# Start-up of the hybrid attention and retention block: constant loads moved to the sync queue, gain semaphore split, first x-tile transposes reordered

A Trainium2 kernel in raw Bass, reviewed for correctness before it was run.

## The reference

~~~python
import jax, jax.numpy as jnp
from jax import lax
import numpy as np
D_MODEL = 1024
BATCH = 1
SEQ = 2048
DEPTH = 1
CHUNK = 64
EXPAND = 2
D_MIX = EXPAND * D_MODEL
D_ATTN = D_MIX // 2
D_RET = D_MIX - D_ATTN
ATT_HEAD_DIM = 64
ATT_HEADS = D_ATTN // ATT_HEAD_DIM
ATT_KV_HEADS = 4
ATT_GROUP = ATT_HEADS // ATT_KV_HEADS
WINDOW = 128
WINDOW_CHUNKS = WINDOW // CHUNK
RET_HEADS = 8
RET_V_DIM = D_RET // RET_HEADS
RET_QK_DIM = RET_V_DIM // 2
EPS = 1e-6
SPLIT_SIZES = (
    D_ATTN,
    ATT_KV_HEADS * ATT_HEAD_DIM,
    ATT_KV_HEADS * ATT_HEAD_DIM,
    D_ATTN,
    RET_HEADS * RET_QK_DIM,
    RET_HEADS * RET_QK_DIM,
    D_RET,
    D_RET,
)
D_IN_PROJ = sum(SPLIT_SIZES)
SPLIT_POINTS = tuple(sum(SPLIT_SIZES[:i + 1]) for i in range(len(SPLIT_SIZES) - 1))
kernel_name = "hybrid_swa_retention_block"
def rms_norm(x, g):
    xf = x.astype(jnp.float32)
    y = xf * lax.rsqrt(jnp.mean(xf * xf, axis=-1, keepdims=True) + EPS) * g.astype(jnp.float32)
    return y.astype(x.dtype)
def window_attention(q, k, v, q_gain, k_gain, sinks):
    b, s = q.shape[0], q.shape[1]
    nc = s // CHUNK
    wc = WINDOW_CHUNKS * CHUNK
    q = rms_norm(q, q_gain)
    k = rms_norm(k, k_gain)
    qb = q.reshape(b, nc, CHUNK, ATT_KV_HEADS, ATT_GROUP, ATT_HEAD_DIM)
    def band(t):
        t = t.reshape(b, nc, CHUNK, ATT_KV_HEADS, ATT_HEAD_DIM)
        tp = jnp.pad(t, ((0, 0), (WINDOW_CHUNKS - 1, 0), (0, 0), (0, 0), (0, 0)))
        return jnp.concatenate([tp[:, i:i + nc] for i in range(WINDOW_CHUNKS)], axis=2)
    kb, vb = band(k), band(v)
    scale = ATT_HEAD_DIM ** -0.5
    scores = jnp.einsum('bnqhgd,bnkhd->bnhgqk', qb, kb).astype(jnp.float32) * scale
    slopes = 2.0 ** (-8.0 * (jnp.arange(ATT_HEADS, dtype=jnp.float32) + 1.0) / ATT_HEADS)
    qi = jnp.arange(CHUNK, dtype=jnp.float32)[:, None] + float((WINDOW_CHUNKS - 1) * CHUNK)
    ki = jnp.arange(wc, dtype=jnp.float32)[None, :]
    dist = jnp.abs(qi - ki)
    bias = -slopes.reshape(ATT_KV_HEADS, ATT_GROUP)[:, :, None, None] * dist
    key_pos = (jnp.arange(nc)[:, None] * CHUNK + jnp.arange(wc)[None, :]
               - (WINDOW_CHUNKS - 1) * CHUNK)
    valid = (key_pos >= 0)[None, :, None, None, None, :]
    scores = jnp.where(valid, scores + bias, -1e30)
    sink = sinks.astype(jnp.float32).reshape(ATT_KV_HEADS, ATT_GROUP)[None, None, :, :, None, None]
    m = jnp.maximum(jnp.max(scores, axis=-1, keepdims=True), sink)
    e = jnp.exp(scores - m)
    p = e / (jnp.sum(e, axis=-1, keepdims=True) + jnp.exp(sink - m))
    out = jnp.einsum('bnhgqk,bnkhd->bnqhgd', p.astype(vb.dtype), vb)
    return out.reshape(b, s, D_ATTN)
def retention(q, k, v, gn_gain):
    b, s = q.shape[0], q.shape[1]
    nc = s // CHUNK
    f32 = jnp.float32
    log_g = jnp.log1p(-(2.0 ** (-5.0 - jnp.arange(RET_HEADS, dtype=f32))))
    qc = q.astype(f32).reshape(b, nc, CHUNK, RET_HEADS, RET_QK_DIM)
    kc = k.astype(f32).reshape(b, nc, CHUNK, RET_HEADS, RET_QK_DIM) * (RET_QK_DIM ** -0.5)
    vc = v.astype(f32).reshape(b, nc, CHUNK, RET_HEADS, RET_V_DIM)
    idx = jnp.arange(CHUNK, dtype=f32)
    dmat = jnp.exp(log_g[:, None, None] * jnp.abs(idx[:, None] - idx[None, :]))
    a = jnp.einsum('bnihd,bnjhd->bnhij', qc, kc) * dmat
    intra = jnp.einsum('bnhij,bnjhe->bnihe', a, vc)
    wk = jnp.exp(log_g[None, :] * (CHUNK - 1.0 - idx)[:, None])
    summ = jnp.einsum('bnjhd,jh,bnjhe->nbhde', kc, wk, vc)
    g_chunk = jnp.exp(log_g * CHUNK)[None, :, None, None]
    def step(r, s_i):
        return g_chunk * r + s_i, r
    r0 = jnp.zeros((b, RET_HEADS, RET_QK_DIM, RET_V_DIM), f32)
    _, r_prev = lax.scan(step, r0, summ)
    wq = jnp.exp(log_g[None, :] * (idx + 1.0)[:, None])
    cross = jnp.einsum('bnihd,ih,nbhde->bnihe', qc, wq, r_prev)
    o = (intra + cross).reshape(b, s, RET_HEADS, RET_V_DIM)
    mu = jnp.mean(o, axis=-1, keepdims=True)
    var = jnp.mean(jnp.square(o - mu), axis=-1, keepdims=True)
    o = (o - mu) * lax.rsqrt(var + EPS)
    o = o.reshape(b, s, D_RET) * gn_gain.astype(f32)
    return o.astype(q.dtype)
def setup_inputs(seed: int = 0) -> dict:
    key = jax.random.key(seed)
    ks = jax.random.split(key, 8)
    f32 = jnp.float32
    x = jax.random.normal(ks[0], (BATCH, SEQ, D_MODEL), f32)
    norm_gain = 1.0 + 0.02 * jax.random.normal(ks[1], (D_MODEL,), f32)
    w_in = jax.random.normal(ks[2], (D_MODEL, D_IN_PROJ), f32) * D_MODEL ** -0.5
    q_norm_gain = 1.0 + 0.02 * jax.random.normal(ks[3], (ATT_HEAD_DIM,), f32)
    k_norm_gain = 1.0 + 0.02 * jax.random.normal(ks[4], (ATT_HEAD_DIM,), f32)
    sink_logits = 0.5 * jax.random.normal(ks[5], (ATT_HEADS,), f32)
    ret_norm_gain = 1.0 + 0.02 * jax.random.normal(ks[6], (D_RET,), f32)
    w_out = jax.random.normal(ks[7], (D_MIX, D_MODEL), f32) * D_MIX ** -0.5
    return {"x": x, "norm_gain": norm_gain, "w_in": w_in, "q_norm_gain": q_norm_gain,
            "k_norm_gain": k_norm_gain, "sink_logits": sink_logits,
            "ret_norm_gain": ret_norm_gain, "w_out": w_out}
def reference(x, norm_gain, w_in, q_norm_gain, k_norm_gain, sink_logits, ret_norm_gain, w_out):
    b, s, _ = x.shape
    for _layer in range(DEPTH):
        h = rms_norm(x, norm_gain)
        proj = jnp.einsum('bsd,de->bse', h, w_in)
        aq, ak, av, ag, rq, rk, rv, rg = jnp.split(proj, SPLIT_POINTS, axis=-1)
        attn = window_attention(
            aq.reshape(b, s, ATT_HEADS, ATT_HEAD_DIM),
            ak.reshape(b, s, ATT_KV_HEADS, ATT_HEAD_DIM),
            av.reshape(b, s, ATT_KV_HEADS, ATT_HEAD_DIM),
            q_norm_gain, k_norm_gain, sink_logits)
        ret = retention(
            rq.reshape(b, s, RET_HEADS, RET_QK_DIM),
            rk.reshape(b, s, RET_HEADS, RET_QK_DIM),
            rv.reshape(b, s, RET_HEADS, RET_V_DIM),
            ret_norm_gain)
        mixed = jnp.concatenate([attn * jax.nn.silu(ag), ret * jax.nn.silu(rg)], axis=-1)
        x = x + jnp.einsum('bse,ed->bsd', mixed, w_out).astype(x.dtype)
    return x
_drawn_inputs = setup_inputs
def setup_inputs(seed=0):
    import zlib
    import numpy as np
    out = dict(_drawn_inputs(seed))
    spreads = {}
    factors = {'norm_gain': 3.077,
     'q_norm_gain': 8.0,
     'k_norm_gain': 8.0,
     'sink_logits': 8.0,
     'ret_norm_gain': 7.063}
    for name, (base, spread) in spreads.items():
        noise = np.random.default_rng([zlib.crc32(name.encode()), seed]).standard_normal(out[name].shape)
        drawn = base * np.exp(spread * noise) if base else spread * noise
        out[name] = __import__('jax').numpy.asarray(drawn.astype(out[name].dtype))
    for name, factor in factors.items():
        out[name] = (out[name] * factor).astype(out[name].dtype)
    return out
~~~

## The kernel before

This version passed the check below.

Parts that the change does not touch are left out, as marked.

~~~python
from contextlib import ExitStack
import concourse.bass as bass
from concourse import mybir
F32 = mybir.dt.float32
F32R = mybir.dt.float32r
ALU = mybir.AluOpType
ACT = mybir.ActivationFunctionType
AX = mybir.AxisListType
P = 128
SEQ, DM = 2048, 1024
CHUNK = 64
HD = 64
HEADS, KVH = 16, 4
RET_HEADS, RV = 8, 128
EPS = 1e-6
BLK = 512
NB = SEQ // BLK
NT = BLK // P
KT = DM // P
NU = KVH
C_AQ, C_AK, C_AV, C_AG, C_RQ, C_RK, C_RV, C_RG = 0, 1024, 1280, 1536, 2560, 3072, 3584, 4608
D_ATTN = 1024
J_QKV, J_AG, J_RQ, J_RK, J_RVG, J_OUT, JOBS = 0, 4, 6, 7, 8, 12, 20
W_SUBS = 8
W_PANELS = 4
W_WIDTH = [384, 512, 512, 512]
W_DMAS = [3, 3, 2, 1]
STEPS = {
# ... lines 29 to 36 left out
X_STEPS = {15: 0, 16: 1, 19: 2, 20: 3}
STAGES = 4
CREDIT_JOB, CREDIT_ACC, CREDIT_SAVE, CREDIT_UPD, CREDIT_WL, CREDIT_STORE = JOBS, 2 * NT, 1, NT, 32, 64
def nth(n, per_unit, j):
    return n * per_unit + (j + 1)
def build(nc, x, norm_gain, w_in, q_gain, k_gain, sinks, ret_gain, w_out, c_bias0, c_bias, c_ret, c_ident, out):
# ... lines 43 to 45 left out
    with ExitStack() as ctx:
        def sb(name, shape, dt=F32):
            return ctx.enter_context(nc.sbuf_tensor(name, shape, dt))
        def pb(name):
            return ctx.enter_context(nc.psum_tensor(name, [P, 512], F32))
        def sem(name):
            return ctx.enter_context(nc.semaphore(name))
# ... lines 53 to 68 left out
        kHL = sb("kHL", [P, 2, CHUNK + BLK], F32R)
        vodd = sb("vodd", [P, NT, 2, HD], F32R)
        veven = sb("veven", [P, NT, 2, HD], F32R)
        kcar = sb("kcar", [P, NU, 2, CHUNK], F32R)
        vcar = sb("vcar", [P, NU, 2, HD], F32R)
        pTH, pTL = sb("pTH", [P, 512], F32R), sb("pTL", [P, 512], F32R)
        mixr = sb("mixr", [P, 2, P])
# ... lines 76 to 82 left out
        kr = sb("kr", [P, BLK])
        rv = sb("rv", [P, 2, 2, 2, RV], F32R)
        gg = sb("gg", [P, 3, 2 * RV])
        kwr, kwH, kwL = sb("kwr", [P, P]), sb("kwH", [P, P], F32R), sb("kwL", [P, P], F32R)
        amr, aH, aL = sb("amr", [P, 2 * P]), sb("aH", [P, 2 * P], F32R), sb("aL", [P, 2 * P], F32R)
        rst = sb("rst", [P, NU, RV])
        rcur, rHL = sb("rcur", [P, RV]), sb("rHL", [P, 2, RV], F32R)
        oraw, mr = sb("oraw", [P, 2, RV]), sb("mr", [P, 2, RV])
        st, mv, ve, grs = sb("st", [P, 2, 6]), sb("mv", [P, 2, 2]), sb("ve", [P, 2]), sb("grs", [P, 2])
        cret = sb("cret", [P, 513])
        cD, cwq, cwk, cg = cret[:, 0:256], cret[:, 256:384], cret[:, 384:512], cret[:, 512:513]
        gain = sb("gain", [P, 2 * RV])
        ident = sb("ident", [P, P])
        ngain = sb("ngain", [P, KT])
        qkg = sb("qkg", [P, 2])
        xss, xms, xr = sb("xss", [P, 1]), sb("xms", [P, 1]), sb("xr", [P, 1])
        jb = [pb("jb0"), pb("jb1")]
        tr, ptb, ob, ab = pb("tr"), pb("ptb"), pb("ob"), pb("ab")
        s2 = ctx.enter_context(nc.psum_tensor("s2", [P, 1024], F32))
        sbk, ro = s2[:, 0:512], s2[:, 512:1024]
        s_parts = s2[:, :].rearrange("p (c r h k) -> p c r h k", c=2, r=2, h=2)
        names = """s_ident s_gains s_mhalf s_zero s_x0 s_x1 s_first0 s_first1 s_first2 s_first3 s_xsq s_xms s_xr s_xn s_xT s_xH s_xL s_accin s_store
            s_w0 s_w1 s_w2 s_w3 s_wh s_wl s_job s_cattn s_cret s_raw s_sq s_voh s_ms s_rstd s_qn s_tq s_tqh s_tql
            s_s s_x s_nm s_exp s_pn s_pt s_pth s_ptl s_pv s_obc s_mixr s_mixh s_mixl s_agt s_gate
            s_qpr s_rqh s_rql s_rkh s_rkl s_rvt s_rvg s_kw s_kwh s_kwl s_a s_am s_ah s_al
            s_i s_rupd s_oh s_oc s_ggm s_rh s_rl s_rcur s_var s_grs s_mr s_mt s_mth s_mtl s_acc s_nsink s_carin s_carry
            s_dve""".split()
        S = {name: sem(name) for name in names}
        s_x = [S["s_x0"], S["s_x1"]]
        s_first = [S["s_first0"], S["s_first1"], S["s_first2"], S["s_first3"]]
        s_w = [S["s_w0"], S["s_w1"], S["s_w2"], S["s_w3"]]
        ro_parts = ro[:, :].rearrange("p (a h e) -> p a h e", a=2, h=2)
        xbanks = ((ptb, ob), (sbk, ab))
        block = ctx.enter_context(nc.Block())
        @block.sync
        def _(sp):
            def panel(n, u, p, chunks=range(4)):
                for c in chunks:
                    sp.wait_ge(S["s_wl"], nth(n, 32, 8 * (p - 1) + 2 * c + 1) + CREDIT_WL)
                    dst, done = stage[:, c], s_w[c]
                    if p < 3:
                        strips = (((0, 256, C_AQ), (256, 64, C_AK), (320, 64, C_AV)),
                                  ((0, 256, C_AG), (256, 128, C_RQ), (384, 128, C_RK)),
                                  ((0, 256, C_RV), (256, 256, C_RG)))[p]
                        for at, w, col in strips:
                            sp.dma_start(dst[:, :, at:at + w],
                                         w_in_v[:, 2 * c:2 * c + 2, bass.ds(u * w + col, w)]).then_inc(done, 16)
                    else:
                        base = (c % 2) * KT
                        sp.dma_start(dst[:, :, :], w_out_v[:, bass.ds(u * 2 + base, 2),
                                                           (c // 2) * 512:(c // 2 + 1) * 512]).then_inc(done, 16)
            def x_tile(b, t):
                if t >= 2:
                    sp.wait_ge(S["s_xT"], nth(b, 4, t - 2))
                else:
                    sp.wait_ge(S[("s_tq", "s_pt")[t]], b * NU * NT)
                sp.dma_start(xbuf[t % 2], x[0, bass.ds(b * BLK + t * P, P), :]).then_inc(s_x[t % 2], 16)
            def rest(b, u, first=False, x_next=False):
                n = b * NU + u
                sp.wait_ge(S["s_carry"], n + 1)
                sp.dma_start(bias[:, 0:256], c_bias0[b, u]).then_inc(S["s_cattn"], 16)
                sp.dma_start(bias[:, 256:512], c_bias[u]).then_inc(S["s_cattn"], 16)
                for a in range(2):
                    sp.dma_start(sink[a * 64:a * 64 + 64, :],
                                 sinks_v[a, bass.ds(u * 2, 2)].partition_broadcast(64),
                                 allow_slow_non_contiguous=True).then_inc(S["s_cattn"], 16)
                sp.wait_ge(S["s_var"], 4 * n + CREDIT_UPD)
                sp.wait_ge(S["s_ggm"], 4 * n + CREDIT_UPD)
                sp.dma_start(cret[:, :], c_ret[u]).then_inc(S["s_cret"], 16)
                sp.dma_start(gain[:, :], ret_gain[bass.ds(u * 256, 256)].partition_broadcast(P)).then_inc(S["s_cret"], 16)
                panel(n, u, 1)
                if first:
                    sp.wait_ge(S["s_store"], 64 * b + 64)
                    sp.wait_ge(S["s_xn"], NT)
                    sp.dma_start(acc[:, :, :], x[0, bass.ds(b * BLK, BLK), :].rearrange("(t p) d -> p t d", p=P)
                                 ).then_inc(S["s_accin"], 16)
                panel(n, u, 2)
                if x_next:
                    x_tile(b + 1, 0)
                panel(n, u, 3)
            def store(b):
                for t in range(NT):
                    sp.wait_ge(S["s_acc"], b * 32 + (24 + 2 * (t + 1) + CREDIT_ACC))
                    sp.dma_start(out[0, bass.ds(b * BLK + t * P, P), :], acc[:, t]).then_inc(S["s_store"], 16)
            def units(b, x_next):
                rest(b, 0, first=True)
                panel(b * NU + 1, 1, 0)
                with sp.Fori(1, NU - 1) as u:
                    rest(b, u)
                    panel(b * NU + u + 1, u + 1, 0)
                rest(b, NU - 1, x_next=x_next)
            for t in range(NT):
                sp.dma_start(acc[:, t], x[0, t * P:(t + 1) * P, :]).then_inc(s_first[t], 16)
                panel(0, 0, 0, (t,))
            with sp.Fori(0, NB - 1) as b:
                units(b, True)
                x_tile(b + 1, 1)
                panel((b + 1) * NU, 0, 0)
                x_tile(b + 1, 2)
                x_tile(b + 1, 3)
                store(b)
            units(NB - 1, False)
            store(NB - 1)
            sp.wait_ge(S["s_store"], 64 * (NB + 1))
        @block.gpsimd
        def _(pool):
            pool.memset(mhalf[:, :], -0.5).then_inc(S["s_mhalf"], 1)
            pool.sem_inc(S["s_wl"], CREDIT_WL)
            pool.sem_inc(S["s_ggm"], CREDIT_UPD)
            pool.wait_ge(S["s_mhalf"], 1)
            def wl(n, p, subs):
                for s in subs:
                    pool.wait_ge(S["s_wh"], nth(n, 32, 8 * p + s))
                    w = W_WIDTH[p]
                    pool.tensor_tensor(wL[p % 2][:, s, 0:w], stage[:, s // 2, s % 2, 0:w],
                                       wH[p % 2][:, s, 0:w].bitcast(F32), ALU.subtract).then_inc(S["s_wl"], 1)
# ... lines 199 to 201 left out
            def rql(n):
                pool.wait_ge(S["s_wl"], nth(n, 32, 21) + CREDIT_WL)
                pool.wait_ge(S["s_rqh"], nth(n, 1, 0))
                for a in range(2):
                    rows = slice(a * 64, a * 64 + 64)
                    pool.tensor_tensor(rqL[rows, a], th[rows, :], rqH[rows, a].bitcast(F32), ALU.subtract
                                       ).then_inc(S["s_rql"], 1)
                    pool.wait_ge(S["s_rql"], nth(n, 2, a))
# ... lines 210 to 212 left out
            def mixl(n, t):
                pool.wait_ge(S["s_mixh"], nth(n, 4, t))
                cols = slice(t * P, (t + 1) * P)
                pool.tensor_tensor(mxL[:, 0:2, cols], mixr[:, :, :], mxH[:, 0:2, cols].bitcast(F32), ALU.subtract
                                   ).then_inc(S["s_mixl"], 1)
# ... lines 218 to 225 left out
            def xpow(b, t):
                pool.wait_ge(S["s_xms"], nth(b, 4, t))
                pool.tensor_tensor(xr[:, :], xms[:, :], mhalf[:, 0:1], ALU.pow).then_inc(S["s_xr"], 1)
            def unit(b, u, nxt, x_next):
                n = b * NU + u
# ... lines 231 to 233 left out
                rpow(n, 3); wl(n, 2, range(6)); rql(n)
                wl(n, 2, (6, 7)); rkl(n); mixl(n, 0); wl(n, 3, (0, 1)); mixl(n, 1); ggm(n, 0)
                wl(n, 3, (2, 3)); ggm(n, 1); wl(n, 3, (4, 5)); gpow(n, 0); mixl(n, 2); ggm(n, 2)
                wl(n, 3, (6, 7)); ggm(n, 3)
                x = lambda t: xpow(b + 1, t) if x_next else None
                w = lambda *subs: wl(n + 1, 0, subs) if nxt else None
                gpow(n, 1); mixl(n, 3); x(0)
                gpow(n, 2); x(1); w(0, 1)
                gpow(n, 3); w(2, 3); w(4, 5); x(2); w(6, 7); x(3)
            for t in range(NT):
                xpow(0, t)
                wl(0, 0, (2 * t, 2 * t + 1))
            with pool.Fori(0, NB - 1) as b:
                with pool.Fori(0, NU - 1) as u:
                    unit(b, u, True, False)
                unit(b, NU - 1, True, True)
            with pool.Fori(0, NU - 1) as u:
                unit(NB - 1, u, True, False)
            unit(NB - 1, NU - 1, False, False)
        @block.scalar
        def _(act):
            act.dma_start(ident[:, :], c_ident).then_inc(S["s_ident"], 16)
            act.dma_start(ngain[:, :], norm_gain.rearrange("(k p) -> p k", p=P), allow_slow_non_contiguous=True
                          ).then_inc(S["s_gains"], 16)
            for half in range(2):
                rows = slice(half * HD, half * HD + HD)
                act.dma_start(qkg[rows, 0:1], q_gain.rearrange("(d o) -> d o", o=1)).then_inc(S["s_gains"], 16)
                act.dma_start(qkg[rows, 1:2], k_gain.rearrange("(d o) -> d o", o=1)).then_inc(S["s_gains"], 16)
            def wh(n, p, subs):
                for s in subs:
                    c = s // 2
                    if s == subs[0]:
                        last = {0: J_OUT - 1 - JOBS, 1: JOBS - 1 - JOBS, 2: J_AG - 1, 3: J_RK}[p]
                        act.wait_ge(S["s_job"], nth(n, JOBS, last) + CREDIT_JOB)
                    if s % 2 == 0 or s == subs[0]:
                        done = sum(W_DMAS[:p + 1])
                        act.wait_ge(s_w[c], n * (16 * sum(W_DMAS)) + 16 * done)
                    w = W_WIDTH[p]
                    act.activation(wH[p % 2][:, s, 0:w], stage[:, c, s % 2, 0:w], ACT.Copy).then_inc(S["s_wh"], 1)
            def qkv(n, t):
                act.wait_ge(S["s_job"], nth(n, JOBS, J_QKV + t) + CREDIT_JOB)
                if t >= 2:
                    act.wait_ge(S["s_qn"], nth(n, 4, t - 2))
                act.activation(raw[:, t % 2], jb[t % 2][:, 0:384], ACT.Copy).then_inc(S["s_raw"], 1)
                act.wait_ge(S["s_raw"], nth(n, 4, t))
                if t >= 1:
                    act.wait_ge(S["s_ms"], nth(n, 4, t - 1))
                act.activation(th[:, 0:320], raw[:, t % 2, 0:320], ACT.Square).then_inc(S["s_sq"], 1)
                act.activation(vodd[:, t, 0], raw[:, t % 2, 320:384], ACT.Copy).then_inc(S["s_voh"], 1)
            def tqh(n, t):
                act.wait_ge(S["s_tq"], nth(n, 4, t))
                for a in range(2):
                    rows = slice(a * 64, a * 64 + 64)
                    act.activation(qS[rows, t, :, a * 64:a * 64 + 64],
                                   tr[rows, 0:256].rearrange("p (c q) -> p c q", q=64), ACT.Copy, scale=qkg[rows, 0:1])
                act.activation(kHL[:, 0, CHUNK + t * P:CHUNK + (t + 1) * P], tr[:, 256:384], ACT.Copy,
                               scale=qkg[:, 1:2]).then_inc(S["s_tqh"], 1)
            def ag(n, i):
                act.wait_ge(S["s_job"], nth(n, JOBS, J_AG + i) + CREDIT_JOB)
# ... lines 293 to 308 left out
            def rqh(n):
                act.wait_ge(S["s_qpr"], nth(n, 1, 0))
                for a in range(2):
                    rows = slice(a * 64, a * 64 + 64)
                    i = act.activation(rqH[rows, a], th[rows, :], ACT.Copy)
                i.then_inc(S["s_rqh"], 1)
            def rk(n):
# ... lines 316 to 358 left out
            def xsq(b, t, first=False):
# ... lines 360 to 363 left out
                if t >= 1:
                    act.wait_ge(S["s_xms"], nth(b, 4, t - 1))
                elif not first:
                    act.wait_ge(S["s_mixr"], b * NU * NT)
                act.activation(gate[:, :], acc[:, t] if first else xbuf[t % 2], ACT.Square, accum_out=xss[:, :]).then_inc(S["s_xsq"], 1)
            def xh(b, t):
                act.wait_ge(S["s_xT"], nth(b, 4, t))
                for h in range(2):
                    for k in range(4):
                        i = act.activation(hTH[:, 4 * h + k, t * P:(t + 1) * P], xbanks[t % 2][h][:, k * P:(k + 1) * P],
                                           ACT.Copy, scale=ngain[:, 4 * h + k:4 * h + k + 1])
                    i.then_inc(S["s_xH"], 1)
            def unit(b, u, nxt, x_next):
                n = b * NU + u
                x = lambda f, t: f(b + 1, t) if x_next else None
                w = lambda *subs: wh(n + 1, 0, list(subs)) if nxt else None
                qkv(n, 0); wh(n, 1, [0, 1, 2])
                qkv(n, 1); wh(n, 1, [3, 4, 5])
                tqh(n, 0); qkv(n, 2); wh(n, 1, [6, 7])
                tqh(n, 1); qkv(n, 3); wh(n, 2, [0, 1])
                tqh(n, 2); rh(n, 0); ag(n, 0); wh(n, 2, [2, 3]); exps(n, 0)
                tqh(n, 3); ag(n, 1); wh(n, 2, [4, 5]); exps(n, 1)
                pth(n, 0); rqh(n); wh(n, 2, [6, 7]); exps(n, 2)
                pth(n, 1); rk(n); obcopy(n, 0); mixh(n, 0); wh(n, 3, [0, 1]); exps(n, 3)
                pth(n, 2); rvg(n, 0); kwh_ah(n, 0); obcopy(n, 1); mixh(n, 1); wh(n, 3, [2, 3])
                rvg(n, 1); rh(n, 1); kwh_ah(n, 1); obcopy(n, 2); ocopy(n, 0); mixh(n, 2); wh(n, 3, [4, 5])
                pth(n, 3); rvg(n, 2); rh(n, 2); kwh_ah(n, 2); ocopy(n, 1); wh(n, 3, [6, 7])
                rvg(n, 3); mth(n, 0); obcopy(n, 3); mixh(n, 3)
                x(xsq, 0); rh(n, 3); kwh_ah(n, 3); ocopy(n, 2); x(xsq, 1)
                mth(n, 1); w(0, 1)
                ocopy(n, 3); w(2, 3); x(xh, 0); mth(n, 2)
                x(xh, 1); w(4, 5); x(xsq, 2); w(6, 7); mth(n, 3)
                x(xsq, 3); x(xh, 2)
                x(xh, 3)
            for t in range(NT):
                xsq(0, t, first=True)
                if t == 1:
                    act.wait_ge(S["s_gains"], 80)
                wh(0, 0, [2 * t, 2 * t + 1])
                if t >= 1:
                    xh(0, t - 1)
            xh(0, NT - 1)
            with act.Fori(0, NB - 1) as b:
                with act.Fori(0, NU - 1) as u:
                    unit(b, u, True, False)
                unit(b, NU - 1, True, True)
            with act.Fori(0, NU - 1) as u:
                unit(NB - 1, u, True, False)
            unit(NB - 1, NU - 1, False, False)
        @block.vector
        def _(v):
            UNIT_LINKS = 44
            link_at = [0, 0]
            def link(ins):
                ins.then_inc(S["s_dve"], 1)
                link_at[0] += 1
                v.wait_ge(S["s_dve"], link_at[1] + link_at[0])
            def sub(out, a, h):
                return v.tensor_tensor(out, a, h.bitcast(F32), ALU.subtract)
            v.memset(rst[:, :, :], 0.0).then_inc(S["s_zero"], 1)
            v.memset(rqH[:, :, :].bitcast(F32), 0.0).then_inc(S["s_zero"], 1)
            v.memset(rqL[:, :, :].bitcast(F32), 0.0).then_inc(S["s_zero"], 1)
            v.memset(kcar[:, :, :, :].bitcast(F32), 0.0).then_inc(S["s_zero"], 1)
            v.memset(vcar[:, :, :, :].bitcast(F32), 0.0).then_inc(S["s_zero"], 1)
            v.sem_inc(S["s_acc"], CREDIT_ACC)
            v.sem_inc(S["s_carry"], CREDIT_SAVE)
            v.sem_inc(S["s_rupd"], CREDIT_UPD)
            v.sem_inc(S["s_var"], CREDIT_UPD)
            v.sem_inc(S["s_store"], CREDIT_STORE)
            v.wait_ge(S["s_zero"], 5)
            v.wait_ge(S["s_gains"], 80)
            def carry_in(n, u):
                v.wait_ge(S["s_carry"], n + 1)
                v.wait_ge(S["s_rupd"], 4 * n + CREDIT_UPD)
                v.wait_ge(S["s_cattn"], 64 * n + 64)
                v.tensor_scalar(nsink[:, :], sink[:, :], -1.0, None, ALU.mult).then_inc(S["s_nsink"], 1)
                v.tensor_copy(kHL[:, :, 0:CHUNK], kcar[:, bass.ds(u, 1)].rearrange("p o h c -> p (o h) c").bitcast(F32))
                v.tensor_copy(veven[0:64, 0], vcar[0:64, bass.ds(u, 1)].rearrange("p o h c -> p (o h) c").bitcast(F32)
                              ).then_inc(S["s_carin"], 1)
                v.tensor_copy(rcur[:, :], rst[:, bass.ds(u, 1)].rearrange("p o c -> p (o c)")).then_inc(S["s_rcur"], 1)
            def qkv(n, u, t):
                v.wait_ge(S["s_sq"], nth(n, 4, t))
                link(v.tensor_reduce(ss[:, :], th[:, 0:320].rearrange("p (h d) -> p h d", d=HD), AX.X, ALU.add))
                v.tensor_scalar(ms[:, :], ss[:, :], 1.0 / HD, EPS, ALU.mult, ALU.add).then_inc(S["s_ms"], 1)
                v.wait_ge(S["s_voh"], nth(n, 4, t))
                link(sub(vodd[:, t, 1], raw[:, t % 2, 320:384], vodd[:, t, 0]))
                v.tensor_copy(veven[64:128, t], vodd[0:64, t].bitcast(F32))
                if t < NT - 1:
                    v.tensor_copy(veven[0:64, t + 1], vodd[64:128, t].bitcast(F32))
                else:
                    v.tensor_copy(vcar[0:64, bass.ds(u, 1)].rearrange("p o h c -> p (o h) c"), vodd[64:128, t].bitcast(F32))
                if t >= 2:
                    v.wait_ge(S["s_tq"], nth(n, 4, t - 2))
                v.wait_ge(S["s_rstd"], nth(n, 4, t))
                v.tensor_tensor(qn[:, t % 2, 0:320].rearrange("p (h d) -> p h d", d=HD),
                                raw[:, t % 2, 0:320].rearrange("p (h d) -> p h d", d=HD),
                                rstd[:, :].unsqueeze(2).broadcast_to([P, 5, HD]), ALU.mult)
                v.tensor_tensor(qn[:, t % 2, 320:384], raw[:, t % 2, 256:320],
                                rstd[:, 4:5].broadcast_to([P, HD]), ALU.mult).then_inc(S["s_qn"], 1)
            def tql(n, t):
                v.wait_ge(S["s_tqh"], nth(n, 4, t))
                for a in range(2):
                    rows, other = slice(a * 64, a * 64 + 64), slice(64 - a * 64, 128 - a * 64)
                    v.scalar_tensor_tensor(out=qS[other, t, :, a * 64:a * 64 + 64],
                                           in0=tr[rows, 0:256].rearrange("p (c q) -> p c q", q=64),
                                           scalar=qkg[rows, 0:1], in1=qS[rows, t, :, a * 64:a * 64 + 64].bitcast(F32),
                                           op0=ALU.mult, op1=ALU.subtract)
                cols = slice(CHUNK + t * P, CHUNK + (t + 1) * P)
                v.scalar_tensor_tensor(out=kHL[:, 1, cols], in0=tr[:, 256:384], scalar=qkg[:, 1:2],
                                       in1=kHL[:, 0, cols].bitcast(F32), op0=ALU.mult, op1=ALU.subtract
                                       ).then_inc(S["s_tql"], 1)
            def part1(n, t):
# ... lines 476 to 482 left out
                bt = four(bias[:, :]) if t == 0 else bias[:, 256:512].rearrange("p (r k) -> p r k", r=2
                                                                                ).unsqueeze(1).broadcast_to([P, 2, 2, P])
                link(v.scalar_tensor_tensor(out=four(xs), in0=s_parts[:, :, :, 0], scalar=HD ** -0.5, in1=bt,
                                            op0=ALU.mult, op1=ALU.add))
                v.scalar_tensor_tensor(out=four(xs), in0=s_parts[:, :, :, 1], scalar=HD ** -0.5, in1=four(xs),
                                       op0=ALU.mult, op1=ALU.add).then_inc(S["s_x"], 1)
                v.wait_ge(S["s_x"], nth(n, 4, t))
# ... lines 490 to 509 left out
            def mix(n, t):
# ... lines 511 to 516 left out
                for a in range(2):
                    rows = slice(a * 64, a * 64 + 64)
                    i = v.tensor_tensor(mixr[rows, :, :],
                                        obt[:, :].rearrange("p (h a q) -> p h a q", h=2, a=2)[:, :, a],
                                        gate[rows, :].rearrange("p (h s) -> p h s", h=2)[:, :, t * P:(t + 1) * P],
                                        ALU.mult)
                i.then_inc(S["s_mixr"], 1)
# ... lines 524 to 552 left out
            def rupd(n, t, u=None):
                v.wait_ge(S["s_i"], nth(n, 4, t))
                for a in range(2):
                    rows = slice(a * 64, a * 64 + 64)
                    new = rcur[rows, :] if t < NT - 1 else rst[rows, bass.ds(u, 1)].rearrange("p o c -> p (o c)")
                    i = v.scalar_tensor_tensor(out=new, in0=rcur[rows, :], scalar=cg[rows, :],
                                               in1=sbk[rows, a * P:(a + 1) * P], op0=ALU.mult, op1=ALU.add)
                i.then_inc(S["s_rupd"], 1)
            def gna(n, t):
# ... lines 562 to 586 left out
            def add(n, b, i):
                v.wait_ge(S["s_job"], nth(n, JOBS, J_OUT + i) + CREDIT_JOB)
                if i == 0:
                    v.wait_ge(S["s_accin"], 16 * b + 16)
                v.wait_ge(S["s_acc"], n * 8 + (i + 1))
                a = acc[:, i // 2, (i % 2) * 512:(i % 2 + 1) * 512]
                v.tensor_tensor(a, a, jb[i % 2][:, :], ALU.add).then_inc(S["s_acc"], 1)
            def xms_(b, t):
                v.wait_ge(S["s_xsq"], nth(b, 4, t))
                v.tensor_scalar(xms[:, :], xss[:, :], 1.0 / DM, EPS, ALU.mult, ALU.add).then_inc(S["s_xms"], 1)
            def xn(b, t, first=False):
                if first and t >= 2:
                    v.wait_ge(S["s_xT"], t - 1)
                v.wait_ge(S["s_xr"], nth(b, 4, t))
                v.tensor_scalar(xbuf[t % 2], acc[:, t] if first else xbuf[t % 2], xr[:, 0:1], None, ALU.mult).then_inc(S["s_xn"], 1)
            def xl(b, t):
                for h in range(2):
                    v.wait_ge(S["s_xH"], nth(b, 8, 2 * t + h))
                    for k in range(4):
                        kk, cols = 4 * h + k, slice(t * P, (t + 1) * P)
                        i = v.scalar_tensor_tensor(out=hTL[:, kk, cols], in0=xbanks[t % 2][h][:, k * P:(k + 1) * P],
                                                   scalar=ngain[:, kk:kk + 1], in1=hTH[:, kk, cols].bitcast(F32),
                                                   op0=ALU.mult, op1=ALU.subtract)
                i.then_inc(S["s_xL"], 1)
            def unit(b, u, x_next):
                n = b * NU + u
# ... lines 613 to 620 left out
                tql(n, 3); part1(n, 1); agg(n, 1); part2(n, 1)
                rq_decay(n); ptl(n, 0); part1(n, 2); part2(n, 2)
                ptl(n, 1); mix(n, 0); part1(n, 3)
                ptl(n, 2); kw_am(n, 0); kwl_al(n, 0); rvg(n, 0); mix(n, 1); part2(n, 3)
                rupd(n, 0); kw_am(n, 1); rl(n, 1); rvg(n, 1); kwl_al(n, 1); mix(n, 2); gna(n, 0)
                ptl(n, 3); gnv(n, 0); rupd(n, 1); kw_am(n, 2); rvg(n, 2); rl(n, 2); kwl_al(n, 2); gnb(n, 0); gna(n, 1)
                rvg(n, 3); gnv(n, 1); mtl(n, 0); kw_am(n, 3); mix(n, 3); gnb(n, 1)
                v.tensor_copy(kcar[:, bass.ds(u, 1)].rearrange("p o h c -> p (o h) c"),
                              kHL[:, :, BLK:BLK + CHUNK].bitcast(F32)).then_inc(S["s_carry"], 1)
                rupd(n, 2); add(n, b, 0); rl(n, 3); kwl_al(n, 3); x(xms_, 0); gna(n, 2)
                mtl(n, 1); gnv(n, 2); add(n, b, 1); x(xn, 0); x(xms_, 1)
                add(n, b, 2); gnb(n, 2); rupd(n, 3, u); gna(n, 3)
                x(xn, 1); mtl(n, 2); gnv(n, 3); add(n, b, 3); x(xl, 0)
                add(n, b, 4); gnb(n, 3); x(xms_, 2); x(xl, 1)
                mtl(n, 3); add(n, b, 5); x(xn, 2); x(xms_, 3)
                add(n, b, 6); x(xn, 3); x(xl, 2)
                add(n, b, 7); x(xl, 3)
                assert link_at[0] == UNIT_LINKS, link_at
            for t in range(NT):
                xms_(0, t)
                xn(0, t, first=True)
                if t >= 1:
                    xl(0, t - 1)
            xl(0, NT - 1)
            with v.Fori(0, NB - 1) as b:
                with v.Fori(0, NU - 1) as u:
                    unit(b, u, False)
                unit(b, NU - 1, True)
            with v.Fori(0, NU - 1) as u:
                unit(NB - 1, u, False)
            unit(NB - 1, NU - 1, False)
        @block.tensor
        def _(pe):
            pe.sem_inc(S["s_job"], CREDIT_JOB)
            pe.wait_ge(S["s_ident"], 16)
            def mm3(o, pairs):
                last = len(pairs) - 1
                for i, ((lh, ll), (rh_, rl_)) in enumerate(pairs):
                    pe.matmul(o, lh, rh_, start=i == 0, stop=False)
                    pe.matmul(o, lh, rl_, start=False, stop=False)
                    m = pe.matmul(o, ll, rh_, start=False, stop=i == last)
                return m
            def bank_free(n, j):
                if j < 2:
                    pe.wait_ge(S["s_acc"], n * 8 + (6 + j + 1))
                elif j < 6:
# ... lines 667 to 677 left out
            def job(n, b, j):
                bank_free(n, j)
                if j < J_AG:
                    pe.wait_ge(S["s_xL"], nth(b, 4, j))
                if j < J_OUT:
                    p = 0 if j < J_AG else 1 if j < J_RVG else 2
                    W, L = wH[p % 2], wL[p % 2]
                    pairs = []
                    for k in range(KT):
                        if j < J_AG or j >= J_RVG:
                            t = j if j < J_AG else j - J_RVG
                            cols = slice(t * P, (t + 1) * P)
                            w = W_WIDTH[p]
                            o = jb[j % 2][:, 0:w]
                            pairs.append(((hTH[:, k, cols], hTL[:, k, cols]), (W[:, k, 0:w], L[:, k, 0:w])))
                        else:
                            f = slice((j - J_AG) * P, (j - J_AG + 1) * P)
                            o = jb[j % 2][:, :]
                            pairs.append(((W[:, k, f], L[:, k, f]), (hTH[:, k, :], hTL[:, k, :])))
                    first = j in (J_QKV, J_AG, J_RVG)
                else:
                    t, h = (j - J_OUT) // 2, (j - J_OUT) % 2
                    p, W, L = 3, wH[1], wL[1]
                    if h == 0:
                        pe.wait_ge(S["s_mixl"], nth(n, 4, t))
                    cols = slice(t * P, (t + 1) * P)
                    o = jb[j % 2][:, :]
                    pairs = [((mxH[:, k, cols], mxL[:, k, cols]), (W[:, 4 * h + k, :], L[:, 4 * h + k, :]))
# ... lines 706 to 718 left out
            def TQ(n, t):
# ... lines 720 to 722 left out
                for c in range(3):
                    m = pe.transpose(tr[:, c * P:(c + 1) * P], qn[:, t % 2, c * P:(c + 1) * P], ident[:, :])
                m.then_inc(S["s_tq"], 1)
            def S_(n, t):
# ... lines 727 to 731 left out
                for par in range(2):
                    win = slice((2 * t + par) * CHUNK, (2 * t + par + 2) * CHUNK)
                    for hp in range(2):
                        m = pe.matmul(s_parts[:, par, hp], qS[:, t, 2 * hp + par], kHL[:, :, win], start=True, stop=True)
                m.then_inc(S["s_s"], 1)
            def PT(n, t):
# ... lines 738 to 740 left out
                for i in range(4):
                    at = (t % 2) * 512 + i * P
                    m = pe.transpose(ptb[:, i * P:(i + 1) * P], sx[:, at:at + P], ident[:, :])
                m.then_inc(S["s_pt"], 1)
            def PV(n, t):
# ... lines 746 to 755 left out
            def A(n, t):
# ... lines 757 to 759 left out
                else:
                    pe.wait_ge(S["s_am"], nth(n, 4, t - 1))
                cols = slice(t * P, (t + 1) * P)
                pe.transpose(ab[:, 256:384], kr[:, cols], ident[:, :])
                m = mm3(ab[:, 0:256].rearrange("p (a i) -> p a i", a=2),
                        [((rkH[:, cols], rkL[:, cols]), (rqH[:, :, cols], rqL[:, :, cols]))])
                m.then_inc(S["s_a"], 1)
            def I(n, t):
# ... lines 768 to 771 left out
                if t >= 1:
                    pe.wait_ge(S["s_oc"], nth(n, 4, t - 1))
                cols = slice(t * P, (t + 1) * P)
                for a in range(2):
                    o, e, v = ro[:, a * 256:(a + 1) * 256], slice(a * P, (a + 1) * P), rv[:, t % 2, a]
                    both = lambda w: w.rearrange("p h e -> p (h e)")
                    pe.matmul(o, rqH[:, a, cols], both(rHL[:, :, :]), start=True, stop=False)
                    pe.matmul(o, aH[:, e], both(v), start=False, stop=False)
                    pe.matmul(o[:, 0:P], rqL[:, a, cols], rHL[:, 0], start=False, stop=False)
                    pe.matmul(o[:, 0:P], aL[:, e], v[:, 0], start=False, stop=True)
                m = mm3(sbk[:, 0:256].rearrange("p (a e) -> p a e", a=2),
                        [((kwH[:, :], kwL[:, :]), (rv[:, t % 2, :, 0], rv[:, t % 2, :, 1]))])
                m.then_inc(S["s_i"], 1)
            def MT(n, t):
# ... lines 786 to 788 left out
                for h in range(2):
                    m = pe.transpose(tr[:, h * P:(h + 1) * P], mr[:, h], ident[:, :])
                m.then_inc(S["s_mt"], 1)
            steps = {"TQ": TQ, "S": S_, "PT": PT, "PV": PV, "A": A, "I": I, "MT": MT}
            def XT(b, t):
                pe.wait_ge(S["s_xn"], nth(b, 4, t))
                if t >= 2:
                    pe.wait_ge(S["s_xL"], nth(b, 4, t - 2))
                for k in range(KT):
                    m = pe.transpose(xbanks[t % 2][k // 4][:, (k % 4) * P:(k % 4 + 1) * P],
                                     xbuf[t % 2][:, k * P:(k + 1) * P], ident[:, :])
                m.then_inc(S["s_xT"], 1)
            def unit(b, u, x_next):
                n = b * NU + u
# ... lines 803 to 818 left out
_OUT_SHAPE = (1, SEQ, DM)
def kernel(**inputs):
# ... lines 821 to 854 left out
    args = [nc.dram_tensor(n, a.shape, F32, kind="ExternalInput").ap() for n, a in arrays.items()]
    out = nc.dram_tensor("out_dram", _OUT_SHAPE, F32, kind="ExternalOutput").ap()
# ... lines 857 to 860 left out
~~~

## The change

The change shortens the prologue before the first projection. The constant loads leave the scalar engine and go onto the sync queue, placed among the first x tiles and weight chunks in the order in which they are needed. The q/k gains get their own semaphore, `s_qkg`, so that the first normalised tiles wait only for `ngain`, and the q/k gains are awaited just before the main loops. On the scalar and vector engines the evacuation of transposed tile 1 moves behind the statistics and weight rounding of all four tiles, so that those are not held up.

~~~diff
--- before.py
+++ after.py
@@ -100,9 +100,9 @@
         tr, ptb, ob, ab = pb("tr"), pb("ptb"), pb("ob"), pb("ab")
         s2 = ctx.enter_context(nc.psum_tensor("s2", [P, 1024], F32))
         sbk, ro = s2[:, 0:512], s2[:, 512:1024]
         s_parts = s2[:, :].rearrange("p (c r h k) -> p c r h k", c=2, r=2, h=2)
-        names = """s_ident s_gains s_mhalf s_zero s_x0 s_x1 s_first0 s_first1 s_first2 s_first3 s_xsq s_xms s_xr s_xn s_xT s_xH s_xL s_accin s_store
+        names = """s_ident s_gains s_qkg s_mhalf s_zero s_x0 s_x1 s_first0 s_first1 s_first2 s_first3 s_xsq s_xms s_xr s_xn s_xT s_xH s_xL s_accin s_store
             s_w0 s_w1 s_w2 s_w3 s_wh s_wl s_job s_cattn s_cret s_raw s_sq s_voh s_ms s_rstd s_qn s_tq s_tqh s_tql
             s_s s_x s_nm s_exp s_pn s_pt s_pth s_ptl s_pv s_obc s_mixr s_mixh s_mixl s_agt s_gate
             s_qpr s_rqh s_rql s_rkh s_rkl s_rvt s_rvg s_kw s_kwh s_kwl s_a s_am s_ah s_al
             s_i s_rupd s_oh s_oc s_ggm s_rh s_rl s_rcur s_var s_grs s_mr s_mt s_mth s_mtl s_acc s_nsink s_carin s_carry
@@ -172,9 +172,18 @@
                     panel(b * NU + u + 1, u + 1, 0)
                 rest(b, NU - 1, x_next=x_next)
             for t in range(NT):
                 sp.dma_start(acc[:, t], x[0, t * P:(t + 1) * P, :]).then_inc(s_first[t], 16)
+                if t == 0:
+                    sp.dma_start(ident[:, :], c_ident).then_inc(S["s_ident"], 16)
                 panel(0, 0, 0, (t,))
+                if t == 0:
+                    sp.dma_start(ngain[:, :], norm_gain.rearrange("(k p) -> p k", p=P), allow_slow_non_contiguous=True
+                                 ).then_inc(S["s_gains"], 16)
+            for half in range(2):
+                rows = slice(half * HD, half * HD + HD)
+                sp.dma_start(qkg[rows, 0:1], q_gain.rearrange("(d o) -> d o", o=1)).then_inc(S["s_qkg"], 16)
+                sp.dma_start(qkg[rows, 1:2], k_gain.rearrange("(d o) -> d o", o=1)).then_inc(S["s_qkg"], 16)
             with sp.Fori(0, NB - 1) as b:
                 units(b, True)
                 x_tile(b + 1, 1)
                 panel((b + 1) * NU, 0, 0)
@@ -251,15 +260,8 @@
                 unit(NB - 1, u, True, False)
             unit(NB - 1, NU - 1, False, False)
         @block.scalar
         def _(act):
-            act.dma_start(ident[:, :], c_ident).then_inc(S["s_ident"], 16)
-            act.dma_start(ngain[:, :], norm_gain.rearrange("(k p) -> p k", p=P), allow_slow_non_contiguous=True
-                          ).then_inc(S["s_gains"], 16)
-            for half in range(2):
-                rows = slice(half * HD, half * HD + HD)
-                act.dma_start(qkg[rows, 0:1], q_gain.rearrange("(d o) -> d o", o=1)).then_inc(S["s_gains"], 16)
-                act.dma_start(qkg[rows, 1:2], k_gain.rearrange("(d o) -> d o", o=1)).then_inc(S["s_gains"], 16)
             def wh(n, p, subs):
                 for s in subs:
                     c = s // 2
                     if s == subs[0]:
@@ -396,14 +398,18 @@
                 x(xsq, 3); x(xh, 2)
                 x(xh, 3)
             for t in range(NT):
                 xsq(0, t, first=True)
+                wh(0, 0, [2 * t, 2 * t + 1])
                 if t == 1:
-                    act.wait_ge(S["s_gains"], 80)
-                wh(0, 0, [2 * t, 2 * t + 1])
-                if t >= 1:
-                    xh(0, t - 1)
+                    act.wait_ge(S["s_gains"], 16)
+                if t == 1:
+                    xh(0, 0)
+                if t == 3:
+                    xh(0, 1)
+                    xh(0, 2)
             xh(0, NT - 1)
+            act.wait_ge(S["s_qkg"], 64)
             with act.Fori(0, NB - 1) as b:
                 with act.Fori(0, NU - 1) as u:
                     unit(b, u, True, False)
                 unit(b, NU - 1, True, True)
@@ -430,9 +436,8 @@
             v.sem_inc(S["s_rupd"], CREDIT_UPD)
             v.sem_inc(S["s_var"], CREDIT_UPD)
             v.sem_inc(S["s_store"], CREDIT_STORE)
             v.wait_ge(S["s_zero"], 5)
-            v.wait_ge(S["s_gains"], 80)
             def carry_in(n, u):
                 v.wait_ge(S["s_carry"], n + 1)
                 v.wait_ge(S["s_rupd"], 4 * n + CREDIT_UPD)
                 v.wait_ge(S["s_cattn"], 64 * n + 64)
@@ -638,11 +643,16 @@
                 assert link_at[0] == UNIT_LINKS, link_at
             for t in range(NT):
                 xms_(0, t)
                 xn(0, t, first=True)
-                if t >= 1:
-                    xl(0, t - 1)
+                if t == 1:
+                    v.wait_ge(S["s_gains"], 16)
+                    xl(0, 0)
+                if t == 3:
+                    xl(0, 1)
+                    xl(0, 2)
             xl(0, NT - 1)
+            v.wait_ge(S["s_qkg"], 64)
             with v.Fori(0, NB - 1) as b:
                 with v.Fori(0, NU - 1) as u:
                     unit(b, u, False)
                 unit(b, NU - 1, True)
~~~

## The check

The check is the build for the chip, then a run in the instruction-level simulator with its race detector on. The run must end, and the outputs must be finite and agree with the reference within bounds. The ways it can end:

A. it passes
B. a data race: two accesses to the same memory (SBUF, PSUM or DRAM) that nothing orders, a PSUM bank conflict among them
C. a semaphore race: a wait that different increments can meet, or an increment or clear that is not ordered with a wait and can change what the wait sees
D. deadlock or hang: instructions wait on each other for ever, whether the build finds the cycle, the simulator stops, or the run times out
E. NaN or inf turns up in an output or on the way
F. wrong values: finite, but they differ from the reference by more than the check allows
G. a read of memory that was never written or still holds another tile's data, or an access out of bounds
H. the build refuses the kernel: no space, an operand or instruction that the hardware rules do not allow, or a check of the builder such as low-precision accumulation
I. the chip stops the program with an error

## The review, before the run

The largest risk is a new cycle among the five engines in the prologue, so the new order was traced in full.

**Order per engine**
- ACT: xsq0, wh(0,1), xsq1, wh(2,3), gains wait, xh0, xsq2, wh(4,5), xsq3, wh(6,7), xh1, xh2, xh3.
- DVE: xms0, xn0, xms1, xn1, gains wait, xl0, xms2, xn2, xms3, xn3, xl1, xl2, xl3.
- Pool is unchanged: xpow(t), then wl(2t, 2t+1).

**Deadlock**
- xn1 needs `s_xr` 2. That is xpow1, behind wl(0,1), which needs only wh(0,1), and ACT issues that straight after xsq0.
- xl0 needs xh0, which needs XT0, which needs xn0 and `s_ident`.
- xsq2 needs xms1, which precedes xl0. xsq3 needs xms2, which needs only xsq2 and xl0.
- xn2 waits `s_xT` >= 1. xn3 waits `s_xT` >= 2, and XT1 needs only `s_xn` 2. So xn3 does not depend on the postponed xl1.
- XT2 needs `s_xn` 3 and `s_xL` 1. XT3 needs `s_xn` 4 and `s_xL` 2. xl1 follows xn3 and needs xh1, which needs XT1, so XT3 is released. xh3 and xl3 then follow.
- The sync queue does not wait for ACT in the prologue. `panel(0, 0, 0, (t,))` waits for `s_wl` at 26, 28, 30 and 32, which the Pool credit of 32 meets.
- wh(0,0) waits for `s_job` 12 against a credit of 20.

**Counts**
- `s_gains` receives one DMA (16), and both waits are now 16.
- `s_qkg` receives four DMAs (64), and both waits are 64. Neither can be met by a partial set.
- `s_ident` is still one DMA and a wait for 16.
- `s_w[c]` still gets three DMAs for panel 0 against a wait for 48.
- xh and xl each run exactly once for tiles 0 to 3 and in order, so the thresholds on `s_xH` (2t+h+1) and `s_xL` (t+1) hold.
- No `link` call lies in the prologue, so the assertion on 44 is untouched.
- The names come to about 86 semaphores, under the 256 on the core that the Trainium skill's overview page gives, of which some are reserved.

**Constants**
- `ngain` is read by xh on ACT and xl on DVE. Each engine waits for `s_gains` before its first use.
- `qkg` is read by `tqh` and `tql`, inside units. Both engines wait for `s_qkg` before their loops.
- `ident` is read by PE after its own wait.
- The `qkg` DMAs keep the same disjoint halves and columns. The `ngain` load keeps `allow_slow_non_contiguous=True`. Both the old and the new queue are HWDGE queues.

**Buffers used again**
- `xbuf[0]` is rewritten by xn2 after XT0, and `xbuf[1]` by xn3 after XT1.
- `xss`: xsq(t) waits for xms(t-1).
- `xms`: rewritten after xn(t-1), which waited for `s_xr`.
- `xr`: xpow(t) waits for xms(t), issued after xn(t-1) on DVE. The pair xn2, xms3 is now adjacent, as xn0, xms1 already was.
- `acc` is reloaded after `s_xn` 4, which is behind every prologue read.

**PSUM**
- Even tiles use `ptb` and `ob`; odd tiles use `sbk` and `ab`.
- XT2 overwrites the even pair after xl0, and XT3 the odd pair after xl1. Each xl(t) finishes behind both halves of xh(t).
- DVE follows ACT by a half, and each half is its own bank, so the two engines do not read one bank together.
- The first unit's writes to `sbk`, `ptb` and `ab` need DVE results issued after xl3.

**Numerics**
No arithmetic, shape or dtype changes; only order and queue do.

**Least trust**
The least certain place is the omitted PE prologue and the other omitted lines. A remaining wait for `s_gains` 80 there would hang. Nothing visible on Pool or PE reads a gain, and both visible waits for 80 were replaced. An interleaved XT and job order on PE was also tried. Job 0 needs wh and wl 6 and 7, and these now run before xh1, so that order is free of a cycle at job 0 too.

Chances: A 94%, B 2%, C 1%, D 1.5%, E 0.2%, F 0.4%, G 0.4%, H 0.4%, I 0.1%.

Forecast: A.

## The result

The version passed the check.

## Which parts matter

Each of these was run through the same check:

- the change without its part at lines 176 to 177 (from `panel(0, 0, 0, (t,))`) of the kernel before: deadlocked ("DeadlockException: Deadlock detected! / simulate(): machine quiescent with 11 timeline(s) still parked — deadlock: /   core 0 I-1105: parked on SemWait { wait: SyncWait { sync_type: semaphore, id: 112, ant_name: Some("s_xms"), wait_mode: sem_ge_imm, wait_value: Some(3), wait_reg: None }, receive_overhead_ns: 35 }")
- the change without its part at lines 255 to 261 (from `act.dma_start(ident[:, :], c_ident).then_inc(S["s_ident"], 16)`) of the kernel before: failed with a data race ("RaceCondition: Single-core race (core 0) / WRITE(ident) without proper synchronization with prior op WRITE(ident) that updates s_ident to 16, but this WRITE only waited on s_ident >= 0. Both are SDMA packets (numbered per (queue, engine) ring, over the whole run, in the order their producers registered them): prior is packets on HWDGE queue of Activation (qActDynamicHW) engines 0,1,2,3,4,5,6,7,8,9,10,11,12,13,14,15 (#0 on engine 0); current is packets on HWDGE queue of SP (qSPDynamicHW) engines 0,1,2,3,4,5,6,7,8,9,10,11,12,13,14,15 (#1 on engine 0): diff")
- the change without its part at lines 400 to 406 (from `if t == 1:`) of the kernel before: deadlocked ("DeadlockException: Deadlock detected! / simulate(): machine quiescent with 22 timeline(s) still parked — deadlock: /   core 0 I-1107: parked on SemWait { wait: SyncWait { sync_type: semaphore, id: 124, ant_name: Some("s_wh"), wait_mode: sem_ge_imm, wait_value: Some(3), wait_reg: None }, receive_overhead_ns: 35 }")

## Why

The version holds because the loads, their counts and their waits moved together, and because the new ACT and DVE orders still release each other's waits.

**Moved loads.** `ident`, `ngain` and `qkg` are now written only from the sync queue. The ACT copies were deleted in the same change.

The run that kept the ACT loads as well failed with a data race, a second write to `ident` that "only waited on s_ident >= 0". So the deletion is required. That run also would have put further increments on `s_gains`; what this does by itself was not run.

The run without the sync-queue loads deadlocked. The printed waiter wants `s_xms` at 3. Two places ask for that value: Pool's `xpow(0, 2)` and ACT's `xsq(0, 3, first=True)`. ACT is held earlier, at `act.wait_ge(S["s_gains"], 16)`, which comes before `xh(0, 0)`. The waiter is therefore Pool, which comes to `xpow(0, 2)` after `wl(0, 0, (2, 3))`. On DVE, `xms_(0, 2)` stands behind `v.wait_ge(S["s_gains"], 16)` and `xl(0, 0)`, so it never issues. Only one of the 11 parked timelines is printed; the rest of the chain is read from the code.

**Counts.** `s_gains` receives 16 and both waits ask for 16. `s_qkg` receives four times 16 and both waits ask for 64.

The run that left the ACT prologue as it was shows the slip. Its `act.wait_ge(S["s_gains"], 80)` stands before `wh(0, 0, [2 * t, 2 * t + 1])` in the trip t = 1, and `s_gains` can reach only 16. ACT stops there. Pool has passed `xpow(0, 1)` and stands in `wl(0, 0, (2, 3))`, waiting for `s_wh` at 3. That is the printed waiter.

By the trace, the old ACT order with the new DVE order has no cycle of its own; the stale 80 is enough. That combination with a corrected count was not run.

**Own semaphore for the q/k gains.** With all five loads on `s_gains` and a wait for 16, parts of several loads could have met the wait. The Trainium skill's page "DMA: Bandwidth & Descriptors" says that engine completions of two transfers sharing a semaphore can fill each other's count. `s_gains` now counts one DMA, and the wait on `s_qkg` needs the whole sum. The shared form was not run.

**Postponed `xh` and `xl`.** DVE now issues `xn(0, 2)` and `xn(0, 3)` before `xl(0, 1)`. Those ask for `s_xT` at 1 and 2, through `v.wait_ge(S["s_xT"], t - 1)`. XT of tiles 0 and 1 asks for `s_xn` and not for `s_xL`, so neither needs the postponed `xl`.

XT of tile 3 asks for `s_xL` at 2 and is released by `xl(0, 1)`. On ACT, `xh(0, 1)` precedes `xh(0, 2)`, and it asks only for XT of tile 1.

Had `xl(0, 0)` been postponed too, with `xh(0, 0)` as it is, XT of tile 2 would merely start later. Had ACT taken `xh(0, 2)` before `xsq(0, 3)` while DVE kept `xl(0, 1)` after `xn(0, 3)`, XT of tile 2 would still need `xn(0, 2)` and `xl(0, 0)` but no later `xl`. That order has no cycle if PE issues XT of tile 2 before job 0, which needs `wh` and `wl` 6 and 7; the PE order is not printed. Neither was run.

**Reuse.** `xss`, `xms` and `xr` keep their old chains: `xsq` waits for `s_xms`, `xpow` for `s_xms`, and `xn` for `s_xr`. The even tiles use `ptb` and `ob`, the odd tiles `sbk` and `ab`. `pe.wait_ge(S["s_xL"], nth(b, 4, t - 2))` keeps XT off a pair until both readers are done.

**Not settled.** The PE prologue is left out above, so its place for job 0 among the transposes rests on the pass. No run removed the DVE waits or the DVE reorder alone. No run shows whether the prologue became shorter.

## On a chip

The pass does not show that the start-up is faster on a chip, where the moved loads run on the same DMA engines as before; the Trainium skill's page "DMA: Bandwidth & Descriptors" says that another issuing engine saves only the issue time. That the data has landed rests on waits for the full sums of 16 and 64, which the same page supports. Nothing shown measures this kernel on a chip.

## The review in hindsight

The forecast was right. Two steps decided it. The first was the trace of waits, above all the finding that "xn3 does not depend on the postponed xl1", which removes the most likely cycle. The second was the count: "`s_gains` receives one DMA (16), and both waits are now 16" and "`s_qkg` receives four DMAs (64), and both waits are 64."

The place given the least trust, "A remaining wait for `s_gains` 80 there would hang", was the right kind of suspicion. The run that kept the old ACT prologue had exactly such a wait and deadlocked.

The review did not say why deleting the ACT loads matters. It checked the new writers but did not state that a constant loaded from two queues would race on its own bytes, as the second run showed. It said of the new semaphores that neither wait can be met by a partial set, but not what a shared `s_gains` with a wait for 16 would have allowed.

## What to carry to other kernels

When a load moves to another queue, check three things as one: the old load is gone, every wait on its semaphore has the new sum, and every reader on each engine still waits. A load left in both places was reported as a data race between the two writes, and one stale threshold hung the kernel. When one group of DMAs is split so that some readers can start earlier, give the early one its own semaphore, because a partial count over several DMAs does not say which data has landed. When evacuations are postponed on two engines, trace each wait to its release with numbers before trusting the new order.
